# A change to a kernel

A Trainium2 kernel in raw Bass. Each change is traced through the code before it is run; then its result is given, and at the end why.

## The inputs

From the reference program:

~~~python
D_MODEL = 1024
BATCH = 1
SEQ = 256
DEPTH = 2
MEM_LEN = 256
EPS = 1e-6
D_FF = 2816
CONV_WIDTH = 3
CONV_CH = D_MODEL // 2
SWA_HEADS = 8
SWA_KV_HEADS = 2
SWA_HEAD_DIM = 64
WINDOW = 128
MOBA_HEADS = 8
MOBA_KV_HEADS = 4
MOBA_HEAD_DIM = D_MODEL // MOBA_HEADS
MOBA_BLOCK = 256
MOBA_TOPK = 3
MOBA_Q_CHUNK = 16
REL_BUCKETS = 32
REL_MAX_DIST = 128
REL_HEADS = SWA_HEADS
XA_HEADS = 4
XA_HEAD_DIM = 128
XA_W = XA_HEADS * XA_HEAD_DIM
N_EVEN = (DEPTH + 1) // 2
N_ODD = DEPTH // 2
SWA_Q_W = SWA_HEADS * SWA_HEAD_DIM
SWA_KV_W = SWA_KV_HEADS * SWA_HEAD_DIM
EVEN_IN = 3 * CONV_CH + SWA_Q_W + 2 * SWA_KV_W
EVEN_MIX = CONV_CH + SWA_Q_W
MOBA_Q_W = MOBA_HEADS * MOBA_HEAD_DIM
MOBA_KV_W = MOBA_KV_HEADS * MOBA_HEAD_DIM
ODD_IN = MOBA_Q_W + 2 * MOBA_KV_W
DEPTH_2 = 1
CHUNK = 64
D_PLE = 256
D_CONV = 512
CONV_WIDTH_2 = 31
N_HEADS_GLA = 4
D_GLA_K = 256
D_GLA_V = 512
HEAD_K = D_GLA_K // N_HEADS_GLA
HEAD_V = D_GLA_V // N_HEADS_GLA
GATE_RANK = 16
GATE_TAU = 16.0
def setup_inputs(seed=0):
    out = dict(first_inputs(seed))
    for name, value in second_inputs(seed + 1).items():
        if name != "x":
            out[name + "_2"] = value
    return out
def setup_inputs(seed=0):
    import zlib
    import numpy as np
    out = dict(_drawn_inputs(seed))
    spreads = {}
    factors = {'ffn1_norm': 3.516,
     'ev_sinks': 4.247,
     'xa_norm': 8.0,
     'mem_norm': 8.0,
     'ffn2_norm': 5.214,
     'conv_b_2': 3.878,
     'conv_ln_g_2': 3.096,
     'conv_ln_b_2': 8.0,
     'gate_b_2': 3.905,
     'gla_norm_2': 3.432,
     'ffn2_norm_2': 3.567,
     'ple_norm_2': 7.155}
    for name, (base, spread) in spreads.items():
        noise = np.random.default_rng([zlib.crc32(name.encode()), seed]).standard_normal(out[name].shape)
        drawn = base * np.exp(spread * noise) if base else spread * noise
        out[name] = __import__('jax').numpy.asarray(drawn.astype(out[name].dtype))
    for name, factor in factors.items():
        out[name] = (out[name] * factor).astype(out[name].dtype)
    return out
~~~

## The kernel

This version passes the check below. Parts that the changes do not touch are left out, as marked.

~~~python
from contextlib import ExitStack
import numpy as np
import concourse.bass as bass
from concourse import mybir
P = 128
T = 256
NT = T // P
D = 1024
KD = D // P
FF = 2816
UC = 256
NJ = FF // UC
# ... lines 13 to 15 left out
SWA_GROUPS = [MOBA_GROUPS[n] for n in (0, 3, 1, 4, 2, 5)]
# ... lines 17 to 25 left out
LEAD = SPL - 1
# ... lines 27 to 38 left out
VECTORS, COL_OF, _at = [], {}, 0
for _input, _name, _n in (("ffn1_norm", "ffn1", 16), ("mem_norm", "mem", 8), ("mix_norm", "mix", 16),
# ... lines 41 to 45 left out
    COL_OF[_name] = _at
# ... lines 47 to 62 left out
    def next(self, name, n=1):
        self.seen[name] += n
        self.eng.wait_ge(self.sems[name], self.seen[name])
    def skip(self, name, n):
        self.seen[name] += n
def build(nc, a, out):
# ... lines 69 to 73 left out
    def ffn_units(gate, up, down):
        col_unit(gate, 0)
        col_unit(up, 0)
        for j in range(1, NJ):
            col_unit(gate, j * UC)
            col_unit(up, j * UC)
            row_unit(down, (j - 1) * UC)
        row_unit(down, (NJ - 1) * UC)
    ffns = []
    def ffn(gate, up, down):
        ffns.append((len(units), gate, up, down))
        ffn_units(gate, up, down)
# ... lines 86 to 132 left out
    for u, (kind, _) in enumerate(units):
        in_slot[u % RAW] += 32 if kind == PAIRED else 16
        landed.append(in_slot[u % RAW])
    with ExitStack() as ctx:
# ... lines 137 to 141 left out
        x = sb("x", [P, NT, D])
        xT = sb("xT", [P, KD, 2, T], F32R)
        xT_hi, xT_lo = xT[:, :, 0, :], xT[:, :, 1, :]
        yT_hi = sb("yT_hi", [P, KD, T], F32R)
        yT_lo = sb("yT_lo", [P, KD, T], F32R)
        memT_hi = sb("memT_hi", [P, KD, T], F32R)
        memT_lo = sb("memT_lo", [P, KD, T], F32R)
# ... lines 149 to 156 left out
        diag = sb("diag", [P, NT, P])
# ... lines 158 to 163 left out
        bank = ctx.enter_context(nc.psum_tensor("bank", [P, 8, 512], F32))
# ... lines 165 to 177 left out
        mem_in = arena[:, 8192:10240].rearrange("p (t d) -> p t d", t=NT)
        junk = arena[:, 0:1024]
        result = arena[:, 0:2048].rearrange("p (t d) -> p t d", t=NT)
# ... lines 181 to 188 left out
        v_sb = arena[:, 9216:10240].rearrange("p (t d) -> p t d", t=NT)
        mem_k = arena[:, 10240:11264].rearrange("p (h t) -> p h t", t=T)
        mem_v = arena[:, 11264:12288].rearrange("p (t d) -> p t d", t=NT)
        col_rows = arena[:, 2176:2432].rearrange("p (a c) -> p a c", a=2)
        swa_k, swa_v = k_sb[:, 0, :], arena[:, 9216:9472].rearrange("p (t d) -> p t d", t=NT)
# ... lines 194 to 204 left out
        g_v = arena[:, 4224:5248].rearrange("p (t d) -> p t d", t=NT)
        g_r = arena[:, 5248:6272].rearrange("p (t d) -> p t d", t=NT)
# ... lines 207 to 219 left out
        o_nat = arena[:, 9344:10368].rearrange("p (t d) -> p t d", t=NT)
        p_in = arena[:, 6144:6656].rearrange("p (t c) -> p t c", t=NT)
        squares = arena[:, 7168:9216].rearrange("p (t d) -> p t d", t=NT)
        ple_gate = arena[:, 9216:11264].rearrange("p (t d) -> p t d", t=NT)
        def tap_diag(tile, j):
            hi, lo = (memT_hi, memT_lo) if tile == 2 else (yT_hi, yT_lo)
# ... lines 226 to 229 left out
        names = """vectors_loaded first_gains_loaded first_gains_psum x_loaded x1_loaded first_part_loaded second_part_loaded first_hi_ready first_lo_ready mem_loaded table_loaded sinks_loaded gain_loaded rank_loaded
# ... lines 231 to 233 left out
            hi_ready lo_ready half_done
            residual mean_sq mem_normed diag_ready scale_psum scale_ready scaled xT_psum xT_hi_ready xT_lo_ready acc_ready
            gate_part_ready up_part_ready gate_summed up_summed gate_scaled up_scaled act_gate_ready hidden_ready hidden_hi_ready hidden_lo_ready
# ... lines 237 to 239 left out
            k_nat_psum k_nat_ready glu_ready conv_psum conv_evac o_square gated mean_psum var_in var_psum gate_ready gate_added with_gain final_sq_ready final_rstd_ready act_result dve_result""".split()
        sem = {n: ctx.enter_context(nc.semaphore(n)) for n in names}
# ... lines 242 to 258 left out
            if kind == PAIRED:
                src = slot.rearrange("p (h k i d) -> p i k h d", k=KD, h=2, i=2)[:, v % 2]
                return src, *(m.rearrange("p (k h d) -> p k h d", k=KD, h=2) for m in (hi, lo))
            return slot[:, (v % 2) * 512:(v % 2 + 1) * 512], hi[:, 0:512], lo[:, 0:512]
# ... lines 263 to 269 stand in the diff
            def load(u, src, i=None):
                slot = u % RAW
                if u >= RAW:
                    ready = 2 * (u - RAW) + 2
                    sp.wait_ge(sem["lo_ready"], ready if i is None else ready + LOOP_HALVES * i)
# ... lines 275 to 286 left out
                if u == 0:
                    x_rows = a["x"][0].rearrange("(t p) d -> p t d", p=P)
                    sp.dma_start(x[:, :, 0:512], x_rows[:, :, 0:512]).then_inc(sem["x_loaded"], 16)
                    sp.dma_start(dst[:, 0:4, :], src[:, 0:4, :]).then_inc(sem["first_part_loaded"], 16)
                    sp.dma_start(x[:, :, 512:D], x_rows[:, :, 512:D]).then_inc(sem["x1_loaded"], 16)
# ... lines 292 to 300 left out
            while u < len(units):
                if done < len(ffns) and u == ffns[done][0]:
                    _, gate, up, down = ffns[done]
# ... lines 304 to 309 left out
                    if u == 0:
                        sp.dma_start(mem_in[:, :, :], a["mem"][0].rearrange("(t p) d -> p t d", p=P))\
# ... lines 312 to 320 left out
                    with sp.Fori(0, loops) as i:
                        for s in range(2):
# ... lines 323 to 326 left out
                            load(u + alone + 2 + 3 * s, down[bass.ds(r0, UC), :].rearrange("(s p) n -> p s n", p=P), i)
# ... lines 328 to 339 left out
        def _(pool):
# ... lines 341 to 344 left out
            pool.affine_select(out=ident[:, :], in_=ident[:, :], compare_op=ALU.not_equal, fill=1.0, base=0,
                               pattern=[[-1, P]], channel_multiplier=1).then_inc(sem["pool_const"], 1)
            pool.memset(rank_w[:, :], 0.0).then_inc(sem["rank_zero"], 1)
            pool.wait_ge(sem["half_done"], 10)
# ... lines 349 to 366 left out
            pool.affine_select(out=bias[:, :, :], in_=bias[:, :, :], compare_op=ALU.is_gt, fill=MASKED, base=0,
                               pattern=[[0, 8], [1, T]], channel_multiplier=-1).then_inc(sem["bias_masked"], 1)
            pool.wait_ge(sem["scale_ready"], 2)
            for n, m in enumerate((conv_c[:, 0, :], conv_u, conv_c[:, 1, :], conv_u, conv_b[:, 0, :], conv_b[:, 1, :])):
                pool.wait_ge(sem["nat_sb"], (1, 2, 4, 5, 6, 7)[n])
                m = m.rearrange("p (s t) -> p s t", s=2)
                pool.tensor_tensor(m, m, scale_row[:, None, :].to_broadcast([P, 2, T]), ALU.mult)\
# ... lines 374 to 380 stand in the diff
                made += 1
                ins.then_inc(sem["gla_const"], 1)
                pool.wait_ge(sem["gla_const"], made)
            for m, value in ((ones, 1.0 / 512), (low_mask, 1.0), (up_mask, 1.0), (reset, 1.0),
                             (score[:, :, :], 0.0)):
                constant(pool.memset(m, value))
            for m, mult, stp, base in ((low_mask, -1, 1, 1), (up_mask, 1, -1, 0)):
                constant(pool.affine_select(out=m, in_=m, compare_op=ALU.is_gt, fill=0.0, base=base,
# ... lines 389 to 392 left out
            for tile in range(DVE_TILES, 4):
                hi, lo = (memT_hi, memT_lo) if tile == 2 else (yT_hi, yT_lo)
                for m, first, n in ((hi, 0, 16), (lo, 16, CONV_TAPS - 16)):
                    m = m[:, :, :].rearrange("p k t -> p (k t)").bitcast(F32)
                    with pool.Fori(0, n) as j:
                        tap = cols[:, bass.ds(4 * j + (COL_OF["conv_w_2"] + 4 * first + tile), 1)]
# ... lines 399 to 408 left out
        def _(act):
            c = Counter(act, sem)
            v_next = [0]
            def split(i=None, v=None):
                v = v_next[0] if v is None else v
                if v >= n_half:
                    return
                slot = (v // 2) % RAW
                if v % 2 == 0:
                    need = landed[v // 2]
                    act.wait_ge(raw_ready[slot], need if i is None else need + 16 * LOOP_HALVES // 2 // RAW * i)
                if v >= SPL:
                    need = v - SPL + 1
                    act.wait_ge(sem["half_done"], need if i is None else need + LOOP_HALVES * i)
                src, hi, _ = raw_half(v)
                act.activation(hi, src, ACT.Copy).then_inc(sem["hi_ready"], 1)
                if i is None:
                    v_next[0] += 1
            def splits(n):
                for _ in range(n):
                    split()
            def mean_square(t, src=x, dst=mean_sq):
                if c.seen["mean_sq"]:
                    act.wait_ge(sem["mean_sq"], c.seen["mean_sq"])
                c.skip("mean_sq", 1)
                act.activation(junk, src[:, t, :], ACT.Square, scale=1.0 / 32,
                               accum_out=dst[:, t:t + 1]).then_inc(sem["mean_sq"], 1)
            def gain_of(gain, k):
                return both_gains[:, k:k + 1] if gain == "both" else cols[:, gain + k:gain + k + 1]
            def xT_his(gain, hi, by_bank=False, ks=range(KD)):
                for k in ks:
                    if by_bank:
                        if k % 2 == 0:
                            c.next("xT_psum")
                        src = bank[:, k // 2, (k % 2) * T:(k % 2 + 1) * T]
                    else:
                        c.next("xT_psum")
                        src = bank[:, k, 0:T]
                    last = act.activation(hi[:, k, :], src, ACT.Copy, scale=gain_of(gain, k))
# ... lines 448 to 457 stand in the diff
            def ffn_step(f, j, i=None, after_sums=None, after_hidden=None):
                g_half = f.v0 + (4 + 6 * (j - 1) if j else 0)
                plus = (lambda k, n: k if i is None else k + n * i)
                jb = j % 2
                n_splits = 6 if 0 < j < NJ - 1 else (4 if j == 0 else 7)
                base = g_half + LEAD
                def gate_low():
                    act.wait_ge(sem["half_done"], plus(g_half + 2, LOOP_HALVES))
                    act.activation(gate_part[:, :, :], bank[:, 0:2, T:2 * T], ACT.Copy).then_inc(sem["gate_part_ready"], 1)
                def up_low():
                    act.wait_ge(sem["half_done"], plus(g_half + 4, LOOP_HALVES))
                    act.activation(up_part[:, :, :], bank[:, 2:4, T:2 * T], ACT.Copy).then_inc(sem["up_part_ready"], 1)
                def silu():
                    act.wait_ge(sem["gate_scaled"], plus(f.j0 + j + 1, 2))
                    act.activation(act_gate[:, jb, :], act_gate[:, jb, :], ACT.Silu).then_inc(sem["act_gate_ready"], 1)
                for n in range(2):
                    split(i, base + n)
                gate_low()
                split(i, base + 2)
                if j == 0:
                    up_low()
                    if after_sums is not None:
                        after_sums()
                    silu()
                else:
                    silu()
                    split(i, base + 3)
                    up_low()
                if j == NJ - 1:
                    split(i, base + 4)
                act.wait_ge(sem["hidden_ready"], plus(f.j0 + j + 1, 2))
                act.activation(hid_hi[:, 2 * jb:2 * jb + 2, :], hidden[:, jb, :].rearrange("p (s t) -> p s t", s=2),
                               ACT.Copy).then_inc(sem["hidden_hi_ready"], 1)
                if after_hidden is not None:
                    after_hidden()
                for n in range(5 if j == NJ - 1 else 4 if j else 3, n_splits):
                    split(i, base + n)
                if i is None:
                    v_next[0] = base + n_splits
            def memory_squares():
                act.wait_ge(sem["mem_loaded"], 16)
                for t in range(NT):
                    mean_square(t, mem_in, mem_sq)
            class Ffn:
                pass
            n_ffn = [0]
            def ffn(after_sums=None):
                f = Ffn()
                f.v0, f.j0 = 2 * ffns[n_ffn[0]][0], NJ * n_ffn[0]
                assert v_next[0] == f.v0 + LEAD
                n_ffn[0] += 1
                ffn_step(f, 0, after_sums=after_sums)
                if n_ffn[0] == 6:
                    y_hi(1, lambda n: (yT_hi[:, 0:2, :], halves(bank[:, 5, :])))
                ffn_step(f, 1)
# ... lines 513 to 520 stand in the diff
                ffn_step(f, NJ - 1)
                assert v_next[0] == f.v0 + FFN_HALVES + LEAD - 1
            def evac(n, dst, b, func=ACT.Copy, src=None):
                act.wait_ge(sem["half_done"], n)
                src = bank[:, b, :] if src is None else src
                act.activation(dst, src, func).then_inc(sem["nat_sb"], 1)
            def evac_nat(n, dst, b, func=ACT.Copy):
                act.wait_ge(sem["half_done"], n)
                for t in range(NT):
# ... lines 530 to 533 left out
            def evac_q(n, b):
                act.wait_ge(sem["half_done"], n)
# ... lines 536 to 566 left out
            def first_split(v, ks, name):
                src, hi, _ = raw_half(v)
                act.activation(hi[:, ks, :], src[:, ks, :], ACT.Copy).then_inc(sem[name], 1)
            early, late = slice(0, 4), slice(4, KD)
            xT_his(COL_OF["ffn1"], xT_hi, ks=range(2))
            act.wait_ge(sem["first_part_loaded"], 16)
# ... lines 573 to 592 stand in the diff
            norm(COL_OF["mix"])
            v = v_next[0] - LEAD
            splits(3)
            evac_q(v + 2, 0)
# ... lines 597 to 603 left out
            act.wait_ge(sem["half_done"], v + 10)
            for t in range(NT):
# ... lines 606 to 609 left out
            soft = softmax_exp(SWA_GROUPS, True)
            for _ in range(4):
                next(soft)
            evac(v + 12, conv_c[:, 1, :], 6)
            splits(2)
            next(soft)
            next(soft)
# ... lines 617 to 630 left out
            def cross(l):
                norm(COL_OF["xa"] + KD * l)
# ... lines 633 to 642 left out
                for _ in softmax_exp(XA_GROUPS, False, from_psum=True):
                    pass
# ... lines 645 to 652 left out
            norm(COL_OF["ffn2"])
            ffn()
            norm(COL_OF["ffn1"] + KD)
            ffn()
            norm(COL_OF["mix"] + KD)
            v = v_next[0] - LEAD
            splits(1)
            for n in range(4):
                splits(2)
                evac_q(v + 2 + 2 * n, n)
# ... lines 663 to 678 stand in the diff
            splits(8)
            cross(1)
            norm(COL_OF["ffn2"] + KD)
            ffn()
            def second_squares():
                for t in range(NT):
                    c.next("residual", 2)
                    mean_square(t)
# ... lines 687 to 691 left out
            norm(COL_OF["mix_2"])
# ... lines 693 to 723 left out
            def conv_evac(tile, b):
                c.next("conv_psum")
                at = COL_OF["conv_b_2"] + tile
# ... lines 727 to 737 left out
            for pair in (slice(0, 2), slice(2, 4)):
                c.next("ln_ready")
                for n in range(pair.start, pair.stop):
                    g, b = COL_OF["ln_g_2"] + n, COL_OF["ln_b_2"] + n
# ... lines 742 to 748 left out
            norm(COL_OF["ffn2_2"])
            ffn()
            norm(COL_OF["ple_2"])
# ... lines 752 to 769 left out
            act.wait_ge(sem["half_done"], n_half)
# ... lines 771 to 781 left out
        def _(dve):
# ... lines 783 to 787 left out
            def split(i=None, v=None):
                v = v_next[0] if v is None else v
                if v >= n_half:
                    return
                dve.wait_ge(sem["hi_ready"], v + 1 if i is None else v + 1 + LOOP_HALVES * i)
                src, hi, lo = raw_half(v)
                dve.tensor_tensor(lo, src, hi.bitcast(F32), ALU.subtract).then_inc(sem["lo_ready"], 1)
                if i is None:
                    v_next[0] += 1
            def splits(n):
                for _ in range(n):
                    split()
# ... lines 800 to 811 left out
            def rstd_of_both():
                c.next("mean_sq", 2)
                rsqrt(rstd, mean_sq, small[:, 4:6], small[:, 6:8])
            def gain_of(gain, k):
                return both_gains[:, k:k + 1] if gain == "both" else cols[:, gain + k:gain + k + 1]
            def xT_los(gain, hi, lo, by_bank=False, ks=range(KD)):
                for k in ks:
                    if by_bank:
                        if k % 2 == 0:
                            c.next("xT_hi_ready")
                        src = bank[:, k // 2, (k % 2) * T:(k % 2 + 1) * T]
                    else:
                        c.next("xT_hi_ready")
                        src = bank[:, k, 0:T]
                    last = dve.scalar_tensor_tensor(lo[:, k, :], src, gain_of(gain, k),
                                                    hi[:, k, :].bitcast(F32), ALU.mult, ALU.subtract)
                    if not by_bank or k % 2:
                        last.then_inc(sem["xT_lo_ready"], 1)
            def norm(gain, scale, n_done, q_factor=None):
                xT_los(gain, xT_hi, xT_lo, ks=range(4))
                dve.wait_ge(sem["half_done"], n_done)
                residual_part(1, 1, scale)
                xT_los(gain, xT_hi, xT_lo, ks=range(4, KD))
                split()
                rstd_of_both()
                if q_factor is not None:
                    link(dve.tensor_scalar(q_scale, rstd, q_factor, None, ALU.mult))
            def diagonal():
                for t in range(NT):
                    last = dve.tensor_scalar(diag[:, t, :], ident[:, :], rstd[:, t:t + 1], None, ALU.mult)
                last.then_inc(sem["diag_ready"], 1)
            def first_norm():
                dve.wait_ge(sem["gain_loaded"], 16)
                for t in range(NT):
                    for n in range(2):
                        part = slice(n * 512, (n + 1) * 512)
                        dve.scalar_tensor_tensor(x[:, t, part], x[:, t, part], rstd[:, t:t + 1], gain_row[:, part],
                                                 ALU.mult, ALU.mult).then_inc(sem["residual"], 1)
                link(dve.tensor_copy(first_rstd, rstd))
            def second_norm():
                rstd_of_both()
# ... lines 853 to 857 left out
            def scaled(n, dst, b):
                dve.wait_ge(sem["half_done"], n)
                dve.tensor_tensor(dst, halves(bank[:, b, :]), scale_row[:, None, :].to_broadcast([P, 2, T]), ALU.mult)\
                    .then_inc(sem["proj_sb"], 1)
            def residual_part(t, n, scale):
                part = x[:, t, n * 512:(n + 1) * 512]
# ... lines 864 to 870 stand in the diff
                        between()
            def ffn_step(f, j, i=None, after_hidden=None, late=False):
                g_half = f.v0 + (4 + 6 * (j - 1) if j else 0)
                plus = (lambda k, n: k if i is None else k + n * i)
                jb = j % 2
                n_splits = 6 if 0 < j < NJ - 1 else (4 if j == 0 else 7)
                base = g_half + LEAD
                both = scale_row[:, None, :].to_broadcast([P, 2, T])
                gate, up = halves(act_gate[:, jb, :]), halves(hidden[:, jb, :])
                def gate_sum():
                    dve.wait_ge(sem["gate_part_ready"], plus(f.j0 + j + 1, 2))
                    dve.tensor_tensor(gate, bank[:, 0:2, 0:T], gate_part[:, :, :], ALU.add).then_inc(sem["gate_summed"], 1)
                def up_sum():
                    dve.wait_ge(sem["up_part_ready"], plus(f.j0 + j + 1, 2))
                    dve.tensor_tensor(up, bank[:, 2:4, 0:T], up_part[:, :, :], ALU.add).then_inc(sem["up_summed"], 1)
                def gate_scale():
                    dve.wait_ge(sem["gate_summed"], plus(f.j0 + j + 1, 2))
                    dve.tensor_tensor(gate, gate, both, ALU.mult).then_inc(sem["gate_scaled"], 1)
                def up_scale():
                    dve.wait_ge(sem["up_summed"], plus(f.j0 + j + 1, 2))
                    dve.tensor_tensor(up, up, both, ALU.mult).then_inc(sem["up_scaled"], 1)
                if j == 0:
                    split(i, base)
                    gate_sum()
                    if late:
# ... lines 896 to 904 stand in the diff
                else:
                    for n in range(2):
                        split(i, base + n)
                    gate_sum()
                    split(i, base + 2)
                    gate_scale()
                    split(i, base + 3)
# ... lines 912 to 917 left out
                if j == NJ - 1:
                    split(i, base + 4)
# ... lines 920 to 923 left out
                if after_hidden is not None:
                    after_hidden()
                if j == NJ - 1:
                    split(i, base + 5)
                    add_residual(0.5, between=lambda: split(i, base + 6))
                else:
                    for n in range(4 if j else 3, n_splits):
                        split(i, base + n)
                if i is None:
                    v_next[0] = base + n_splits
            class Ffn:
                pass
            n_ffn = [0]
            def ffn(late=False):
                f = Ffn()
                f.v0, f.j0 = 2 * ffns[n_ffn[0]][0], NJ * n_ffn[0]
                n_ffn[0] += 1
                ffn_step(f, 0, late=late)
                if n_ffn[0] == 6:
                    y_lo(1, lambda n: (yT_lo[:, 0:2, :], halves(bank[:, 5, :]), yT_hi[:, 0:2, :]))
                ffn_step(f, 1)
# ... lines 945 to 952 stand in the diff
                ffn_step(f, NJ - 1, after_hidden=vector_columns if n_ffn[0] == 1 else None)
                return f.v0 + FFN_HALVES
            def halves(m):
                return m.rearrange("p (s t) -> p s t", s=2)
# ... lines 957 to 1004 left out
            def memory_scale():
                c.next("mean_sq", 2)
                rsqrt(mem_rstd, mem_sq, small[:, 4:6], small[:, 6:8])
                for t in range(NT):
                    dve.tensor_scalar(mem_in[:, t, :], mem_in[:, t, :], mem_rstd[:, t:t + 1], None, ALU.mult)\
                        .then_inc(sem["mem_normed"], 1)
            def vector_columns():
                c.next("vectors_psum")
                link(dve.tensor_copy(cols[:, FIRST_COLS:N_COLS], bank[:, 0, FIRST_COLS:N_COLS]))
                g = COL_OF["ffn1_2"]
# ... lines 1015 to 1017 left out
            def first_split(v, ks, hi_name, n, lo_name):
                dve.wait_ge(sem[hi_name], n)
                src, hi, lo = raw_half(v)
                dve.tensor_tensor(lo[:, ks, :], src[:, ks, :], hi[:, ks, :].bitcast(F32), ALU.subtract)\
                    .then_inc(sem[lo_name], 1)
            early, late = slice(0, 4), slice(4, KD)
            xT_los(COL_OF["ffn1"], xT_hi, xT_lo, ks=range(2))
# ... lines 1025 to 1040 stand in the diff
            diagonal()
            v = v_next[0] - LEAD
            for n in range(2):
                link(dve.memset(conv_v[:, n, 0:2], 0.0))
            dve.wait_ge(sem["sinks_loaded"], 16)
            link(dve.tensor_scalar(neg_sink, sink, -1.0, None, ALU.mult))
            split()
# ... lines 1048 to 1053 left out
            def conv_taps(n):
                y = halves(conv_y[:, n, :])
                w = COL_OF["conv_w"]
# ... lines 1057 to 1063 left out
            dve.wait_ge(sem["half_done"], v + 9)
            dve.tensor_tensor(swa_k, bank[:, 4, 0:T], scale_row[:, :], ALU.mult).then_inc(sem["proj_sb"], 1)
            conv_product(0)
            split()
            conv_taps(0)
            dve.wait_ge(sem["bias_masked"], 1)
            soft = logits(SWA_GROUPS, True, True)
            norms = normalise(SWA_GROUPS, True)
            next(soft)
            next(soft)
            split()
            for _ in soft:
                pass
            next(norms)
            next(norms)
            splits(2)
            next(norms)
            next(norms)
            splits(2)
            for _ in norms:
                pass
# ... lines 1085 to 1095 left out
            split()
# ... lines 1097 to 1101 left out
            def cross(l, end):
                norm(COL_OF["xa"] + KD * l, scale=1.0, n_done=end, q_factor=128.0 ** -0.5)
                splits(6 if l == 0 else 2)
                for _ in logits(XA_GROUPS, False, False):
                    pass
                splits(2)
                for _ in normalise(XA_GROUPS, False):
                    pass
# ... lines 1110 to 1118 left out
            norm(COL_OF["ffn2"], scale=1.0, n_done=end)
            diagonal()
            end = ffn()
            norm(COL_OF["ffn1"] + KD, scale=0.5, n_done=end)
            diagonal()
            end = ffn()
            norm(COL_OF["mix"] + KD, scale=0.5, n_done=end, q_factor=128.0 ** -0.5)
# ... lines 1126 to 1129 left out
            splits(5)
            for n in range(2):
                scaled(v + 10 + 2 * n, k_sb[:, 2 * n:2 * n + 2, :], 4 + n)
                splits(2 if n == 0 else 1)
# ... lines 1134 to 1152 stand in the diff
            y_lo(4, lambda n: (yT_lo[:, 4 * (n // 2):4 * (n // 2) + 4, (n % 2) * P:(n % 2 + 1) * P],
                               bank[:, y_bank(n % 2, n // 2), :].rearrange("p (i q) -> p i q", i=4),
                               yT_hi[:, 4 * (n // 2):4 * (n // 2) + 4, (n % 2) * P:(n % 2 + 1) * P]))
            v = v_next[0] - LEAD
            splits(8)
            add_residual(1.0)
            end = cross(1, v + 9)
            norm(COL_OF["ffn2"] + KD, scale=1.0, n_done=end)
# ... lines 1161 to 1163 left out
            end = ffn(late=True)
            norm(COL_OF["mix_2"], scale=0.5, n_done=end)
            diagonal()
            v = v_next[0] - LEAD
            split()
            scale_copy(7)
            dve.wait_ge(sem["half_done"], v + 2)
            dve.tensor_tensor(rank_x[:, :], bank[:, 0, 0:T], scale_row[:, :], ALU.mult).then_inc(sem["proj_sb"], 1)
            split()
# ... lines 1173 to 1176 left out
            for i in range(2):
                g = COL_OF["gate_b_2"] + i
# ... lines 1179 to 1211 left out
            w = COL_OF["conv_w_2"]
            for n in range(DVE_TILES):
                b = COL_OF["conv_b_2"] + n
# ... lines 1215 to 1223 left out
            for n in range(8):
                taps(1 + 3 * n, 4 + 3 * n)
                split()
# ... lines 1227 to 1248 left out
            link(dve.tensor_tensor(g_r[:, :, :], g_r[:, :, :], gla_gain[:, None, :].to_broadcast([P, NT, 512]), ALU.mult))
# ... lines 1250 to 1275 left out
            split()
# ... lines 1277 to 1279 left out
            norm(COL_OF["ffn2_2"], scale=1.0, n_done=v + 8)
            diagonal()
            end = ffn()
            norm(COL_OF["ple_2"], scale=0.5, n_done=end)
            splits(10)
            dve.wait_ge(sem["gain_loaded"], 32)
            dve.wait_ge(sem["half_done"], n_half - 4)
# ... lines 1287 to 1296 left out
            def root(t, base, last):
                square, y, u = (final_tmp[:, n:n + 1] for n in (1, 2, 3))
                link(dve.tensor_scalar(square, last, base, None, ALU.add))
# ... lines 1300 to 1308 left out
            base = final_tmp[:, 0:1]
# ... lines 1310 to 1314 left out
            link(dve.tensor_scalar(base, final_sq[:, 0:1], EPS, None, ALU.add))
            root(0, base, final_sq[:, 1:2])
# ... lines 1317 to 1323 left out
            link(dve.scalar_tensor_tensor(base, final_sq[:, 2:3], EPS, final_sq[:, 3:4], ALU.add, ALU.add))
            dve.wait_ge(sem["final_sq_ready"], 5)
            root(1, base, final_sq[:, 4:5])
# ... lines 1327 to 1329 left out
        def _(pe):
            c = Counter(pe, sem)
            v_next = [0]
            def split_ready(v, i):
                pe.wait_ge(sem["lo_ready"], v + 1 if i is None else v + 1 + LOOP_HALVES * i)
# ... lines 1335 to 1343 left out
            X, Y, MEM, HID = (xT_hi, xT_lo), (yT_hi, yT_lo), (memT_hi, memT_lo), (hid_hi, hid_lo)
            def opening(vs, product, before_last=None):
# ... lines 1346 to 1353 left out
                for n in range(len(vs)):
                    if n == len(vs) - 1 and before_last is not None:
# ... lines 1356 to 1360 left out
                    last.then_inc(sem["half_done"], 1)
            def two_units(before_last=None):
                vs = [take() for _ in range(4)]
                opening(vs, lambda n, k: products(bank[:, n // 2, (n % 2) * T:(n % 2 + 1) * T], w_cols(vs[n], k),
                                                  xk(X, k), n % 2 == 0 and k == 0, k == KD - 1, shared=True), before_last)
            def transposed(v, dst, xs, i=None):
# ... lines 1367 to 1369 left out
                last.then_inc(sem["half_done"], 1)
            def wide_product(v, b, k):
                hi, lo = w_cols(v, k)
                if k:
                    pe.matmul(bank[:, b, T:2 * T], lo, xT_hi[:, k, :], start=False, stop=False)
                last = pe.matmul(bank[:, b, :], hi, xT[:, k, :, :], start=k == 0, stop=k == KD - 1)
# ... lines 1376 to 1384 stand in the diff
                split_ready(v, None)
                for t in range(NT):
                    for k in range(KD):
                        last = products(dst[:, t, :], tuple(m[:, k, t * P:(t + 1) * P] for m in xs), w_cols(v, k),
                                        k == 0, k == KD - 1)
                last.then_inc(sem["half_done"], 1)
# ... lines 1391 to 1396 left out
            def nat_unit(b, xs):
# ... lines 1398 to 1400 left out
                for t in range(NT):
# ... lines 1402 to 1405 left out
                last.then_inc(sem["half_done"], 2)
            def row_half(v, out_of, ys, tile, start, stop, i=None, before_second=None):
                split_ready(v, i)
                for t in range(NT):
                    if t == 1 and before_second is not None:
# ... lines 1411 to 1414 left out
                last.then_inc(sem["half_done"], 1)
            def x_transposes(t, ks):
                for k in ks:
                    last = pe.transpose(bank[:, k, t * P:(t + 1) * P], x[:, t, k * P:(k + 1) * P], ident[:, :])
# ... lines 1419 to 1427 stand in the diff
                    for s in ss:
                        last = products(d_bank(t, n), tuple(m[:, tile + s, t * P:(t + 1) * P] for m in ys),
                                        w_cols(v + s, n, 512), False, s == 1)
                        if t == 1 and n == 1:
                            last.then_inc(sem["half_done"], 1)
# ... lines 1433 to 1449 stand in the diff
                last_rows(take(), ys, n_tiles - 2)
                take()
            def scale_broadcast(b):
                c.next("diag_ready")
                pe.matmul(bank[:, b, 0:T], unit_sq[:, :], diag[:, :, :].rearrange("p t i -> p (t i)"), start=True,
                          stop=True).then_inc(sem["scale_psum"], 1)
            n_ffn = [0]
            def ffn(late=False, first_up=None, loaded=False):
                v0, j0 = 2 * ffns[n_ffn[0]][0], NJ * n_ffn[0]
                n_ffn[0] += 1
                assert v_next[0] == v0
# ... lines 1461 to 1474 stand in the diff
                    if j == NJ - 1:
                        last_rows(v, HID, 2 * (j % 2))
                        return
                    for s in range(2):
                        row_half(v + s, d_bank, HID, 2 * (j % 2) + s, j == 0 and s == 0, False, i)
                        if s == 0 and between is not None:
                            between()
                if loaded:
                    for pair in ((0, 1), (2, 3)):
                        for n in pair:
# ... lines 1485 to 1489 left out
                            if n == 0:
                                pe.wait_ge(sem["x1_loaded"], 16)
                                for t in range(NT):
                                    x_transposes(t, range(4, KD))
                        for n in pair:
# ... lines 1495 to 1499 left out
                            last.then_inc(sem["half_done"], 1)
                else:
                    opening(range(v0, v0 + 4), lambda n, k: wide_product(v0 + n, n, k))
                if late:
                    c.skip("residual", 4)
                if first_up is not None:
                    first_up()
                gate_up(1)
                if first_up is not None:
                    c.next("y_lo_ready")
                down(0, v0 + 8)
# ... lines 1511 to 1517 stand in the diff
                        down(j - 1, v0 + 6 * j + 2, i)
                gate_up(NJ - 1)
                down(NJ - 2, v0 + 6 * (NJ - 1) + 2, between=vectors if n_ffn[0] == 1 else None)
                down(NJ - 1, v0 + FFN_HALVES - 2)
                v_next[0] = v0 + FFN_HALVES
            def score_groups(groups, q_of, k_of, which=None, b0=0):
                for g in range(len(groups)) if which is None else which:
# ... lines 1525 to 1528 left out
            def score_pair(groups, pair, q_of, k_of):
                (t, heads, nk), (_, others, _) = (groups[g] for g in pair)
# ... lines 1531 to 1554 left out
            def vectors():
                pe.wait_ge(sem["gate_summed"], NJ)
                pe.wait_ge(sem["vectors_loaded"], 16 * (len(VECTORS) - 2))
                n = N_COLS - P
                pe.wait_ge(sem["gain_loaded"], 16)
                for k in range(KD):
                    pe.transpose(bank[:, 0, T + k:T + k + 1], gain_row[0:1, k * P:(k + 1) * P], ident[0:1, 0:1])
                pe.transpose(bank[:, 0, 0:P], col_rows[:, 0, :], ident[:, :])
# ... lines 1563 to 1570 stand in the diff
                        last = pe.transpose(bank[:, k // 2, at:at + P], mem_in[:, t, k * P:(k + 1) * P], ident[:, :])
                    if k % 2:
                        last.then_inc(sem["xT_psum"], 1)
            def transpose_p():
                pe.wait_ge(sem["p_loaded"], 16)
                for k in range(2):
                    for t in range(NT):
# ... lines 1578 to 1585 left out
            pe.wait_ge(sem["x_loaded"], 16)
            for k in range(4):
                for t in range(NT):
                    x_transposes(t, (k,))
            ffn(loaded=True)
            two_units()
            scale_broadcast(5)
# ... lines 1593 to 1596 left out
            natural(take(), bank[:, 5, 0:T].rearrange("p (t f) -> p t f", t=NT), X)
# ... lines 1598 to 1653 left out
            scale_broadcast(7)
# ... lines 1655 to 1680 left out
            ffn(late=True)
            rank_v = (take(), take())
            q_v = (take(), take())
            def rank_half(n, first_wait):
# ... lines 1685 to 1689 left out
                last.then_inc(sem["half_done"], 1)
            def q_part(n, ks):
                split_ready(q_v[n], None)
                for k in ks:
# ... lines 1694 to 1701 left out
            q_part(0, range(4, KD)).then_inc(sem["half_done"], 1)
            q_part(1, range(4, KD)).then_inc(sem["half_done"], 1)
            scale_broadcast(7)
# ... lines 1705 to 1724 left out
            for b, (k, q) in ((0, (k_neg, q_dec)), (2, (k_pos, q_neg))):
                c.next("gla_operands")
                for h in range(2):
                    for tt in range(NT):
# ... lines 1729 to 1734 left out
            for tt in range(NT):
# ... lines 1736 to 1760 left out
            for h in range(2):
                for tt in range(NT):
# ... lines 1763 to 1775 left out
            for head in range(4):
                for tt in range(NT):
# ... lines 1778 to 1804 left out
            for tile in range(4):
                v = take()
                split_ready(v, None)
                for t in range(NT):
# ... lines 1809 to 1813 left out
                last.then_inc(sem["half_done"], 1)
# ... lines 1815 to 1819 left out
            vs = [take() for _ in range(4)]
            split_ready(vs[-1], None)
            for t in range(NT):
                for n in range(2):
                    for v, tile in zip(vs, range(4, KD)):
                        last = products(gate_bank(t, n), tuple(m[:, tile, t * P:(t + 1) * P] for m in X),
                                        w_cols(v, n, 512), False, tile == KD - 1)
                        if t == 1 and n == 1:
                            last.then_inc(sem["half_done"], 1)
# ... lines 1829 to 1844 left out
~~~

## The check

Each version is built for the chip and then run in the instruction-level simulator with its race detector on. The run must end, and the outputs must be finite and agree with the reference within bounds. A version can fail by a data race, a semaphore race, a deadlock, NaN or inf, wrong values, a read of memory that it has not written, or a refusal by the build. The simulator fills memory that was never written with NaN and refuses most reads of bytes that still belong to an earlier tile.

## Change 1, to the kernel above

~~~diff
--- before.py
+++ after.py
@@ -263,7 +263,7 @@
         FFN_HALVES = 2 * 3 * NJ
         LOOP_HALVES = 2 * 6
         def first_loop_step(n):
-            return 2 if n else 4
+            return 2 if n else 6
         out_rows = out[0].rearrange("(t p) d -> p t d", p=P)
         @block.sync
         def _(sp):
@@ -374,7 +374,7 @@
                     .then_inc(sem["scaled"], 1)
             pool.wait_ge(sem["max_ready"], 6)
             pool.dma_start(bias[:, :, :], by_distance).then_inc(sem["bias_loaded"], 16)
-            pool.wait_ge(sem["half_done"], 2 * ffns[3][0])
+            pool.wait_ge(sem["half_done"], 2 * ffns[3][0] + 16)
             made = 0
             def constant(ins):
                 nonlocal made
@@ -448,10 +448,10 @@
                     if not by_bank or k % 2:
                         last.then_inc(sem["xT_hi_ready"], 1)
             def norm(gain):
-                c.next("residual", 2)
+                xT_his(gain, xT_hi, ks=range(4))
+                c.next("residual", 3)
                 mean_square(0)
-                xT_his(gain, xT_hi, ks=range(4))
-                c.next("residual", 2)
+                c.next("residual")
                 mean_square(1)
                 xT_his(gain, xT_hi, ks=range(4, KD))
                 split()
@@ -513,8 +513,10 @@
                 first_j = first_loop_step(n_ffn[0] - 1)
                 if n_ffn[0] == 1:
                     memory_squares()
-                    ffn_step(f, 2, after_hidden=lambda: xT_his(COL_OF["mem"], memT_hi, by_bank=True))
-                    ffn_step(f, 3)
+                    ffn_step(f, 2)
+                    ffn_step(f, 3, after_hidden=lambda: xT_his(COL_OF["mem"], memT_hi, by_bank=True))
+                    ffn_step(f, 4)
+                    ffn_step(f, 5)
                 with act.Fori(0, (NJ - 1 - first_j) // 2) as i:
                     ffn_step(f, first_j, i)
                     ffn_step(f, first_j + 1, i)
@@ -573,20 +575,20 @@
             first_split(0, early, "first_hi_ready")
             xT_his(COL_OF["ffn1"], xT_hi, ks=range(2, 4))
             first_split(1, early, "first_hi_ready")
-            xT_his(COL_OF["ffn1"], xT_hi, ks=range(4, KD))
             act.wait_ge(raw_ready[0], landed[0])
             first_split(0, late, "hi_ready")
             first_split(1, late, "hi_ready")
+            act.wait_ge(sem["x_loaded"], 16)
+            act.wait_ge(sem["x1_loaded"], 16)
+            mean_square(0)
+            mean_square(1)
+            xT_his(COL_OF["ffn1"], xT_hi, ks=range(4, KD))
             act.wait_ge(sem["second_part_loaded"], 16)
             first_split(2, early, "first_hi_ready")
             first_split(3, early, "first_hi_ready")
-            act.wait_ge(sem["x_loaded"], 16)
-            act.wait_ge(sem["x1_loaded"], 16)
-            mean_square(0)
             act.wait_ge(raw_ready[1], landed[1])
             first_split(2, late, "hi_ready")
             first_split(3, late, "hi_ready")
-            mean_square(1)
             v_next[0] = 4
             splits(LEAD - 4)
             ffn()
@@ -663,16 +665,13 @@
             splits(4)
             soft = softmax_exp(MOBA_GROUPS, False)
             for n in range(2):
-                next(soft)
+                for _ in range(3):
+                    next(soft)
                 evac_nat(v + 14 + 2 * n, v_sb[:, :, n * T:(n + 1) * T], 6 + n)
                 splits(2)
-            next(soft)
             evac(v + 18, mem_k[:, 0:2, :], 6, src=halves(bank[:, 6, :]))
             splits(2)
-            next(soft)
             evac(v + 20, mem_k[:, 2:4, :], 7, src=halves(bank[:, 7, :]))
-            for _ in soft:
-                pass
             probT_copies(MOBA_GROUPS, 0)
             y_hi(4, lambda n: (yT_hi[:, 4 * (n // 2):4 * (n // 2) + 4, (n % 2) * P:(n % 2 + 1) * P],
                                bank[:, y_bank(n % 2, n // 2), :].rearrange("p (i q) -> p i q", i=4)))
@@ -864,7 +863,7 @@
                 dve.scalar_tensor_tensor(part, d_bank(t, n), scale, part, ALU.mult, ALU.add)\
                     .then_inc(sem["residual"], 1)
             def add_residual(scale, between=None):
-                for t, n in ((0, 0), (0, 1), (1, 0)):
+                for t, n in ((0, 0), (1, 0), (0, 1)):
                     c.next("acc_ready")
                     residual_part(t, n, scale)
                     if between is not None and (t, n) == (0, 0):
@@ -896,9 +895,9 @@
                         first_norm()
                     up_sum()
                     split(i, base + 1)
-                    split(i, base + 2)
                     if late:
                         second_norm()
+                    split(i, base + 2)
                     scale_copy(4)
                     gate_scale()
                     up_scale()
@@ -945,8 +944,10 @@
                 first_j = first_loop_step(n_ffn[0] - 1)
                 if n_ffn[0] == 1:
                     memory_scale()
-                    ffn_step(f, 2, after_hidden=lambda: xT_los(COL_OF["mem"], memT_hi, memT_lo, by_bank=True))
-                    ffn_step(f, 3)
+                    ffn_step(f, 2)
+                    ffn_step(f, 3, after_hidden=lambda: xT_los(COL_OF["mem"], memT_hi, memT_lo, by_bank=True))
+                    ffn_step(f, 4)
+                    ffn_step(f, 5)
                 with dve.Fori(0, (NJ - 1 - first_j) // 2) as i:
                     ffn_step(f, first_j, i)
                     ffn_step(f, first_j + 1, i)
@@ -1025,16 +1026,16 @@
             first_split(0, early, "first_hi_ready", 1, "first_lo_ready")
             xT_los(COL_OF["ffn1"], xT_hi, xT_lo, ks=range(2, 4))
             first_split(1, early, "first_hi_ready", 2, "first_lo_ready")
-            xT_los(COL_OF["ffn1"], xT_hi, xT_lo, ks=range(4, KD))
             first_split(0, late, "hi_ready", 1, "lo_ready")
             first_split(1, late, "hi_ready", 2, "lo_ready")
+            xT_los(COL_OF["ffn1"], xT_hi, xT_lo, ks=range(4, KD))
             first_split(2, early, "first_hi_ready", 3, "first_lo_ready")
             first_split(3, early, "first_hi_ready", 4, "first_lo_ready")
+            rstd_of_both()
             first_split(2, late, "hi_ready", 3, "lo_ready")
             first_split(3, late, "hi_ready", 4, "lo_ready")
             v_next[0] = 4
             splits(LEAD - 4)
-            rstd_of_both()
             diagonal()
             end = ffn()
             norm(COL_OF["mix"], scale=0.5, n_done=end, q_factor=0.125)
@@ -1134,19 +1135,15 @@
             dve.wait_ge(sem["bias_loaded"], 32)
             soft = logits(MOBA_GROUPS, False, True)
             norms = normalise(MOBA_GROUPS, False)
-            next(soft)
-            next(soft)
+            for _ in range(3):
+                next(soft)
             splits(2)
-            next(soft)
-            next(norms)
-            splits(2)
-            next(soft)
-            next(norms)
-            splits(2)
-            next(soft)
-            next(norms)
-            next(soft)
-            splits(2)
+            for _ in soft:
+                pass
+            for _ in range(2):
+                next(norms)
+                next(norms)
+                splits(2)
             for _ in norms:
                 pass
             probT_copies(MOBA_GROUPS, 1)
@@ -1376,9 +1373,11 @@
                 if not k:
                     pe.matmul(bank[:, b, T:2 * T], lo, xT_hi[:, k, :], start=False, stop=False)
                 return last
-            def wide(v, b, i):
+            def wide(v, b, i, between=None):
                 split_ready(v, i)
                 for k in range(KD):
+                    if k == 4 and between is not None:
+                        between()
                     last = wide_product(v, b, k)
                 last.then_inc(sem["half_done"], 1)
             def natural(v, dst, xs):
@@ -1419,9 +1418,9 @@
                     if t == 1:
                         last.then_inc(sem["xT_psum"], 1)
             def rest_of_x():
-                c.next("residual")
-                x_transposes(0, (7,))
-                x_transposes(1, range(4, 8))
+                c.next("residual", 2)
+                for t in range(NT):
+                    x_transposes(t, range(4, KD))
             def last_rows(v, ys, tile):
                 split_ready(v + 1, None)
                 def group(t, n, ss):
@@ -1433,17 +1432,13 @@
                     if 1 in ss and not (t == 1 and n == 1):
                         last.then_inc(sem["acc_ready"], 1)
                 group(0, 0, (0, 1))
+                group(1, 0, (0, 1))
+                c.next("residual")
+                x_transposes(0, range(4))
                 group(0, 1, (0, 1))
                 c.next("residual")
-                x_transposes(0, range(4))
-                group(1, 0, (0, 1))
-                c.next("residual")
-                x_transposes(0, (4, 5))
-                group(1, 1, (0,))
-                c.next("residual")
-                x_transposes(0, (6,))
                 x_transposes(1, range(4))
-                group(1, 1, (1,))
+                group(1, 1, (0, 1))
             def row_units(n_tiles, ys):
                 for tile in range(n_tiles - 2):
                     row_half(take(), d_bank, ys, tile, tile == 0, False)
@@ -1461,14 +1456,14 @@
                 def gate_up(j, i=None):
                     v = v0 + 4 + 6 * (j - 1)
                     for n in range(4):
-                        if j == 1 and n == (3 if late else 1):
+                        if j == 1 and n == 1 and not late:
                             scale_broadcast(4)
-                        if j == 3 and i is None and n in (0, 2):
+                        if j == 4 and i is None and n in (0, 2):
                             c.next("xT_lo_ready", 2)
                         if n in (0, 2):
                             ready = j0 + j
                             pe.wait_ge(sem["up_summed" if n else "gate_summed"], ready if i is None else ready + 2 * i)
-                        wide(v + n, n, i)
+                        wide(v + n, n, i, between=(lambda: scale_broadcast(4)) if late and j == 1 and n == 2 else None)
                 def down(j, v, i=None, between=None):
                     ready = j0 + j + 1
                     pe.wait_ge(sem["hidden_lo_ready"], ready if i is None else ready + 2 * i)
@@ -1511,7 +1506,7 @@
                 first_j = first_loop_step(n_ffn[0] - 1)
                 for j in range(2, first_j):
                     gate_up(j)
-                    down(j - 1, v0 + 6 * j + 2, between=memory if j == 2 else None)
+                    down(j - 1, v0 + 6 * j + 2, between=memory if j == 3 else None)
                 with pe.Fori(0, (NJ - 1 - first_j) // 2) as i:
                     for j in (first_j, first_j + 1):
                         gate_up(j, i)
@@ -1563,8 +1558,8 @@
                 pe.transpose(bank[:, 0, P:N_COLS], col_rows[0:n, 1, :], ident[0:n, 0:n]).then_inc(sem["vectors_psum"], 1)
             def memory():
                 c.next("mem_normed", 2)
-                pe.wait_ge(sem["gate_summed"], 3)
-                pe.wait_ge(sem["up_summed"], 3)
+                pe.wait_ge(sem["gate_summed"], 4)
+                pe.wait_ge(sem["up_summed"], 4)
                 for k in range(KD):
                     for t in range(NT):
                         at = (k % 2) * T + t * P
~~~

### Trace

1. Hunks in order.
 - `first_loop_step(0)` 4→6 (trip count of the first ffn).
 - Pool: the `half_done` wait before the GLA constants is 16 higher.
 - ACT `norm`: `xT_his` 0..3 first, then `residual` waits of 3 and 1.
 - ACT ffn 0: static steps 2..5, memory work in step 3.
 - ACT start: both `mean_square` calls moved, `xT_his` 4..7 later.
 - ACT MOBA: three `next(soft)` per `evac_nat`, drain removed.
 - DVE `add_residual`: order (0,0),(1,0),(0,1).
 - DVE late step 0: `second_norm()` before `split(base+2)`.
 - DVE ffn 0 steps; DVE start, `rstd_of_both` earlier.
 - DVE MOBA: `soft`/`norms`/`splits` rearranged.
 - PE `wide(between)`, `rest_of_x`, `last_rows`, `gate_up`, `memory` at j==3 with sums of 4 (banks 0..7; `acc_ready`, `residual`, `xT_psum`).

2. Loop count. NJ=11. Ffn 0 now runs (10-6)//2 = 2 trips over j = 6,7 and 8,9, then step 10. Others run 4 trips from 2. The parity `j % 2` is kept, since 6 is even. The loader's `alone` and `loops` lines are left out.

3. Pool wait. The threshold lies within ffn 3 (66 halves), so it is reachable. It starts the constants later, after the same earlier work. Consumers are held by `gla_const` or unseen waits. Nothing printed breaks.

4. New residual order. Does PE match DVE? PE: group(0,0), group(1,0), wait residual 1, transpose x tile 0 k 0..3, group(0,1), wait residual 2, transpose tile 1 k 0..3, group(1,1). `acc_ready` increments come for (0,0),(1,0),(0,1), as DVE consumes them. Residual 1 covers `x[:,0,0:512]`, residual 2 covers `x[:,1,0:512]`: each transpose reads finished columns. `rest_of_x` waits two more, 4 in all, as before (3+1), before banks 4..7 are overwritten. ACT squares tile 0 after residual 3 ((0,0),(1,0),(0,1)) and tile 1 after 4. This closes, provided DVE's fourth part waits for the true last half.

5. `half_done` in `last_rows`: group(1,1) increments once per s, two in all, still after the three other groups' rows. ACT's split `base+6` of step 10 needs `half_done` v0+64, met before `last_rows`. No cycle.

6. Memory work. PE j==3: gate_up(3), first half of down(2), then `memory` waits for 4 gate and 4 up sums, which are steps 0..3. Banks 0..3 are free. ACT and DVE handle it in step 3. gate_up(4) waits 2+2 `xT_lo_ready`, matching four pair increments (`if not by_bank or k % 2`). In other ffns j==4 has `i` set, so the wait is not taken. Closed.

7. Late broadcast. It now sits at k==4 of n==2. Is there a cycle? DVE does `up_sum` before `second_norm`, and PE's n==2 needs only that sum and a split that DVE supplies without PE's broadcast. ACT's squares follow `up_low`. Bank 4 gets a start=True group while bank 2 is open: the Trainium skill's PSUM page makes the zero region one bank, so bank 2's bits stay. Closed.

8. Start. ACT squares wait `x_loaded` and `x1_loaded`. PE's k 4..7 transposes wait only for `x1_loaded`. DVE late splits wait `hi_ready` 1 and 2, which ACT now issues before `xT_his` 4..7. `rstd_of_both` waits `mean_sq` 2, issued by ACT before its second-part splits. No cycle.

9. ACT MOBA. Six `next` calls, as the SWA use also makes six (4+2). ACT splits stay 4+2+2+2 = 10.

10. DVE MOBA, split count. Before: `splits(2)` after the first two `next(soft)`, then three more: 8 splits. After: one `splits(2)`, then `for _ in range(2): next(norms) next(norms) splits(2)`: 2+4 = 6. Are two splits lost? The printed neighbours `splits(5)`, `splits(2 if n == 0 else 1)` and `splits(8)` are not altered, and no added line makes them up. ACT still does 1+8+10 = 19 after `norm`. So DVE's `v_next` is two short after MOBA.

11. Effect. Let V be MOBA's first half; its units take 20 halves (`evac(v + 20, ...)`). The output projection is V+20..V+27, ending at `half_done` V+28. In DVE, `v = v_next[0] - LEAD` was V+19, and `cross(1, v+9)` passed V+28, which confirms the old count of 19. Now v = V+17 and the value is V+26.

12. Follow it. `cross` calls `norm(..., n_done=end)`: `xT_los` ks 0..3, `dve.wait_ge(sem["half_done"], V+26)`, `residual_part(1, 1, 1.0)`, which reads `d_bank(1,1)`. `half_done` V+26 means halves to V+25 are done, which is true before `last_rows` of V+26 and V+27. Does some other wait order group(1,1) first? The three `acc_ready` exclude it (`not (t == 1 and n == 1)`). The `xT_hi_ready` waits descend from `xT_psum`, incremented by `x_transposes(1, range(4))`, issued before group(1,1). So DVE's read of that bank is unordered with PE's accumulating matmuls into it. The PSUM page of the Trainium skill names that same-bank overlap a collision. Fault found.

13. Can a hang come first? PE's last projection half needs `lo_ready` V+28; DVE's `splits(8)` brings it to V+25+LEAD, and LEAD is at least 4 by `splits(LEAD - 4)`. PE gets through. Whether draining `soft` stalls in MOBA depends on left-out PE lines. Later, `ffn_step` uses explicit `base = g_half + LEAD`, so two halves are never split into `lo`. `lo_ready` can then reach n_half-2 at most, and PE's last `split_ready` cannot be met: a certain hang, at the latest there. The printed DVE `ffn` has no assert on `v_next` to refuse the build.

14. Weighing. The residual order, memory move and late broadcast all close. The DVE MOBA block loses two splits. The first consequence met is the unordered read of the (1,1) accumulator bank after the MOBA output projection, a race on any schedule under a detector. The starved `lo_ready` is a later hang. The forecast is a data race, with deadlock as runner-up if the simulator reports the stall first.

Verdict before the run: it fails with a data race (chance of passing: 4 in 100).

### Result

The version failed with a data race.

~~~text
PsumBankConflict: PSUM bank conflict (core 0): DVE READ(bank) and the earlier PE WRITE(bank) both use PSUM bank 7, partitions 0-31, and nothing orders them: the earlier instruction is PE instruction #4672 and engine DVE is only synchronized with PE instructions through #4666.
Prior Instruction I-9655 :  PE Matmult out=[dt.float32@bank_set+3584:[[4096, 128], [1, 512]]] in=[dt.float32r@w_hi_set+3584:[[6144, 128], [1, 512]], dt.float32r@yT_lo_set+1920:[[2048, 128], [1, 128]]] start_tensor_calc=False stop_tensor_calc=True tile_size=(128, 128) tile_position=(0, 0)  update:S[half_done]++1
Current Instruction I-4217 : DVE TensorScalarPtr wait:S[half_done]>=266 out=[dt.float32@x_set+1536:[[2048, 128], [1, 512]]] in=[dt.float32@bank_set+3584:[[4096, 128], [1, 512]], 1, dt.float32@x_set+1536:[[2048, 128], [1, 512]]] op0=AluOpType.mult reverse0=False op1=AluOpType.add reverse1=False apply_transpose=False is_tensor_scalar_addr=False is_scalar_tensor_tensor=True is_tensor_tensor_scan=False negate_second_output=False  update:S[residual]++1
~~~

## Trying a fix

Steps 10 to 12 found this: DVE instruction I-4217 waits for `half_done` >= 266, step 12's V+26, while PE's `half_done` writer I-9655 fills bank 7. The threshold should be 268. A repair must supply two DVE splits; after the `norms` drain, no earlier wait moves.

~~~diff
--- before.py
+++ after.py
@@ -1147,4 +1147,5 @@
             for _ in norms:
                 pass
+            splits(2)
             probT_copies(MOBA_GROUPS, 1)
             y_lo(4, lambda n: (yT_lo[:, 4 * (n // 2):4 * (n // 2) + 4, (n % 2) * P:(n % 2 + 1) * P],
~~~

Eight MOBA splits restore `v_next`, so `cross(1, v + 9)` waits for 268 and `lo_ready` keeps pace with the halves. The added splits wait for ACT's last two, which ACT issues before its own probability copies, and the kernel before the change also split before the DVE copies, so a cycle is unlikely. What remains is the code after the stop, chiefly the late broadcast and reordered `second_norm`, which the race may have hidden. Chance of passing: 86 in 100.

The patched version passed the check.

The pass confirms that two more DVE splits in the MOBA block remove the conflict, and that the late broadcast and reordered `second_norm`, on which the forecast had doubts, bring no failure in the simulator; no run tested those hunks alone, and the patched version was not run on a chip. It cures the fault and keeps every hunk. The last two splits lose their interleaving with `norms`; after the `soft` drain is another possible place, untried.

## Why change 1 failed

A threshold built on `v = v_next[0] - LEAD` is right only if DVE has made the number of splits that the offset added to `v` counts on. For `v + 9` to be V+28 here, `v_next[0]` must have moved 19 on from V + `LEAD`. Before the change four `splits(2)` calls kept that count, and the wait in `norm` was the only guard of the (1,1) part, since `acc_ready` leaves it out.

The Trainium skill's PSUM page makes a TensorE write and a VectorE read of one bank and quadrant at once a collision. A chip could also read an unfinished sum, so it could be harmed too.

The trace in hindsight. Step 10 decided the case by counting 8 splits against 6, and steps 11 and 12 carried it to the (1,1) read. Step 6 gives a false reason for a true conclusion: in the other ffns `first_j` is 2, so `gate_up` gets `i` only with `j` 2 and 3 and is never called with `j` 4; that is why the `xT_lo_ready` wait is not taken there. The message's threshold fits V = 240. The old value V+28 had rested on split lines that are partly left out; the pass agrees with it. Step 13's later stall on `lo_ready` was never reached, because the race came first, and the patched version makes the two missing `lo` halves. The pass also settles, for the simulator, what steps 2, 3, 9 and 13 left open about the unseen loader, Pool, softmax and PE lines.

To carry over. When split calls are regrouped around generators, total them per engine before and after, because a threshold formed from `v_next[0] - LEAD` moves with the count. Then check which read relies on that threshold alone, here the (1,1) part that `acc_ready` leaves out.
